# A change to a kernel

A Trainium2 kernel in Tile. Each change is traced through the code before it is run; then its result is given, and at the end why.

## The inputs

From the reference program:

~~~python
D_MODEL = 2048
BATCH = 1
SEQ = 512
DEPTH = 1
CHUNK = 64
Q_BLOCK = 128
HEAD_DIM = 64
D_MIX = D_MODEL
N_GROUPS = 4
GROUP_W = D_MIX // N_GROUPS
SB_HEADS = GROUP_W // HEAD_DIM
SB_WINDOW = 1024
DIFF_HEADS = GROUP_W // (2 * HEAD_DIM)
DIFF_WINDOW = 1024
LRU_BLOCKS = 8
LRU_BW = GROUP_W // LRU_BLOCKS
LRU_C = 8.0
LRU_CONV = 4
SC_CONV = 3
D_FF = 2 * D_MODEL
FFN_CONV = 3
N_BUCKETS = 32
MAX_DISTANCE = 128
N_IN_BLOCKS = 11
IN_COLS = N_IN_BLOCKS * GROUP_W
NORM_EPS = 1e-6
NEG_INF = -1e30
kernel_name = "hybrid_parallel_group_stream_encoder"
_drawn_inputs = setup_inputs
def setup_inputs(seed: int = 0) -> dict:
    key = jax.random.key(seed)
    ks = jax.random.split(key, 17)
    f32 = jnp.float32
    nrm = lambda k, s: jax.random.normal(k, s, dtype=f32)
    u = jax.random.uniform(ks[11], (DEPTH, GROUP_W), dtype=f32, minval=0.9, maxval=0.999)
    a0 = u ** (1.0 / LRU_C)
    return {
        "x": nrm(ks[0], (BATCH, SEQ, D_MODEL)),
        "norm_gains": 1.0 + 0.01 * nrm(ks[1], (DEPTH, 4, D_MODEL)),
        "w_in": nrm(ks[2], (DEPTH, D_MODEL, IN_COLS)) * D_MODEL ** -0.5,
        "w_out": nrm(ks[3], (DEPTH, D_MIX, D_MODEL)) * D_MIX ** -0.5,
        "rel_bias": 0.5 * nrm(ks[4], (N_BUCKETS, DIFF_HEADS)),
        "diff_lambda": 0.1 * nrm(ks[5], (DEPTH, 4, HEAD_DIM)),
        "diff_subln_g": 1.0 + 0.01 * nrm(ks[6], (DEPTH, 2 * HEAD_DIM)),
        "lru_conv_w": nrm(ks[7], (DEPTH, LRU_CONV, GROUP_W)) * LRU_CONV ** -0.5,
        "lru_conv_b": 0.01 * nrm(ks[8], (DEPTH, GROUP_W)),
        "lru_w_gate": nrm(ks[9], (DEPTH, 2, LRU_BLOCKS, LRU_BW, LRU_BW)) * LRU_BW ** -0.5,
        "lru_b_gate": 0.01 * nrm(ks[10], (DEPTH, 2, GROUP_W)),
        "lru_lambda": jnp.log(a0) - jnp.log1p(-a0),
        "sc_conv_w": nrm(ks[12], (DEPTH, SC_CONV, GROUP_W)) * SC_CONV ** -0.5,
        "ffn_w_up": nrm(ks[13], (DEPTH, D_MODEL, 2 * D_FF)) * D_MODEL ** -0.5,
        "ffn_conv_w": nrm(ks[14], (DEPTH, FFN_CONV, 2 * D_FF)) * FFN_CONV ** -0.5,
        "ffn_w_down": nrm(ks[15], (DEPTH, D_FF, D_MODEL)) * D_FF ** -0.5,
    }
def setup_inputs(seed=0):
    import zlib
    import numpy as np
    out = dict(_drawn_inputs(seed))
    spreads = {}
    factors = {'norm_gains': 3.023,
     'diff_subln_g': 64.0,
     'lru_conv_b': 15.893,
     'lru_b_gate': 64.0,
     'diff_lambda': 2.903}
    for name, (base, spread) in spreads.items():
        noise = np.random.default_rng([zlib.crc32(name.encode()), seed]).standard_normal(out[name].shape)
        drawn = base * np.exp(spread * noise) if base else spread * noise
        out[name] = __import__('jax').numpy.asarray(drawn.astype(out[name].dtype))
    for name, factor in factors.items():
        out[name] = (out[name] * factor).astype(out[name].dtype)
    return out
~~~

## The kernel

This version passes the check below. Parts that the changes do not touch are left out, as marked.

~~~python
from contextlib import ExitStack
import numpy as np
import concourse.bass as bass
import concourse.tile as tile
from concourse import mybir
from concourse._compat import with_exitstack
F32 = mybir.dt.float32
F32R = mybir.dt.float32r
AF = mybir.ActivationFunctionType
ALU = mybir.AluOpType
PSUM = bass.MemoryType.PSUM
DRAM = bass.MemoryType.DRAM
P = 128
S = 512
D = 2048
KT = D // P
FF = 2 * D
EPS = 1e-6
ALL = slice(0, S)
HALVES = (slice(0, S // 2), slice(S // 2, S))
NEG = -1e30
LAM_INIT = 0.8 - 0.6
PC = {}
_n = 0
for _name, _w in (("g", 64), ("lru_w", 16), ("lru_b", 4), ("b_gate", 8), ("lam", 4), ("sc_w", 12),
                  ("ffn_w", 192), ("sub_g", 1), ("dl", 256), ("rel", 4)):
    PC[_name] = _n
    _n += _w
NPAR = _n
CI, CT, C1, CJ, CH = 0, 128, 256, 384, 512
NCON = CH + 640
KB = {0: (0, 512), 1: (512, 384), 3: (896, 128), 2: (1024, 256)}
BANKS = ((0, 512, (0,)), (512, 512, (1, 3)), (1024, 256, (2,)))
@with_exitstack
# ... lines 35 to 40 stand in the diff
    big = ctx.enter_context(tc.tile_pool(name="big", bufs=16))
    dram = ctx.enter_context(tc.tile_pool(name="dram", bufs=1, space=DRAM))
    mm = ctx.enter_context(tc.tile_pool(name="mm", bufs=4, space=PSUM))
    pa = ctx.enter_context(tc.tile_pool(name="pa", bufs=4, space=PSUM))
    def mm_tile():
        return mm.tile([P, S], F32, name="mm")
# ... lines 47 to 53 stand in the diff
    ident = con[:, CI:CI + P]
    ones = con[:, C1:C1 + P]
    flip = con[:, CJ:CJ + P]
    def pc(name, i=0):
# ... lines 58 to 107 stand in the diff
            V.tensor_tensor(out=lo, in0=src, in1=hi.bitcast(F32), op=ALU.subtract)
        else:
            A.activation(out=hi, in_=src, func=AF.Copy, scale=scale)
            V.scalar_tensor_tensor(out=lo, in0=src, scalar=scale, in1=hi.bitcast(F32),
                                   op0=ALU.mult, op1=ALU.subtract)
    def rstd_of(ss, n, dst, tmp):
        w = dst.shape[-1]
        v = tmp()[:, 0:w]
        V.tensor_scalar(out=v, in0=ss, scalar1=1.0 / n, scalar2=EPS, op0=ALU.mult, op1=ALU.add)
        y = tmp()[:, 0:w]
        A.activation(out=y, in_=ss, func=AF.Ln, scale=1.0 / n, bias=eps)
        A.activation(out=y, in_=y, func=AF.Exp, scale=-0.5)
        V.tensor_tensor(out=v, in0=v, in1=y, op=ALU.mult)
        V.tensor_tensor(out=v, in0=v, in1=y, op=ALU.mult)
        V.tensor_scalar(out=v, in0=v, scalar1=-0.5, scalar2=1.5, op0=ALU.mult, op1=ALU.add)
        V.tensor_tensor(out=dst, in0=v, in1=y, op=ALU.mult)
    held_back = []
# ... lines 125 to 131 stand in the diff
                tc.add_manual_dep(ins.ins, i.name, mybir.DependencyInfo(
                    mybir.DependencyClass.NoSync, mybir.DependencyReason.DATA), reason="table sets")
        return ins
    act_h = [act.tile([P, S], F32R, name=f"ah{k}") for k in range(KT)]
    act_l = [act.tile([P, S], F32R, name=f"al{k}") for k in range(KT)]
    natural = list(range(KT))
    y_d = [dram.tile([P, S], F32, name=f"y_d{k}") for k in range(KT)]
    x1_d = [dram.tile([P, 4, S], F32, name=f"x1_d{q}") for q in range(4)]
    f_d = dram.tile([4, 640], F32, name="f_d")
    with ExitStack() as ph:
        t2p = ph.enter_context(tc.tile_pool(name="t2p", bufs=8))
        t5p = ph.enter_context(tc.tile_pool(name="t5p", bufs=6))
        ph1 = ph.enter_context(tc.tile_pool(name="ph1", bufs=1))
        sm = ph.enter_context(tc.tile_pool(name="sm", bufs=4))
        def t2(dt=F32):
            return t2p.tile([P, S], dt, name="t2")
        def t515():
            return t2p.tile([P, 515], F32, name="t515", bufs=2)
        def t5(dt=F32):
            return t5p.tile([P, 1280], dt, name="t5")
        def big_tile(dt=F32):
            return big.tile([P, S], dt, name="big")
        ssum = ph1.tile([P, S], F32, name="ssum")
# ... lines 155 to 163 stand in the diff
                    A.activation(out=sq, in_=xr[:, kk], func=AF.Square)
                    if c + kk == 0:
                        G.tensor_copy(out=ssum, in_=sq)
                    else:
                        G.tensor_tensor(out=ssum, in0=ssum, in1=sq, op=ALU.add)
        wg = ph1.tile([P, 8, P], F32, name="wg")
        tri_r = const.tile([P, P], F32R, name="tri_r")
        ones_r = const.tile([P, P], F32R, name="ones_r")
        rstd0 = ph1.tile([P, S], F32, name="rstd0")
        rstd0q = ph1.tile([P, S], F32, name="rstd0q")
        rcol = ph1.tile([P, 4], F32, name="rcol")
        def load_consts():
            nc.sync.dma_start(out=par[:, 64:NPAR], in_=params[:, 64:NPAR])
            nc.sync.dma_start(out=con, in_=consts[:, 0:CH])
            nc.sync.dma_start(out=wg, in_=wgate)
# ... lines 179 to 204 stand in the diff
            nc.sync.dma_start(out=y_d[k], in_=y)
        def lru_group(pair, before=None):
            xs, gs = {}, {}
            def evac(u, ps):
                b = 2 * pair + u // 2
                if u % 2 == 0:
                    xs[b] = t515()
                    V.memset(xs[b][:, 0:3], 0.0)
                    mul_rstd(xs[b][:, 3:515], ps)
                else:
                    gs[b] = big_tile()
                    mul_rstd(gs[b], ps)
            in_group(pair, evac, before=before)
            return xs, gs
        lru0 = lru_group(0, first)
        negb = ph1.tile([P, 8], F32, name="negb")
        V.tensor_scalar(out=negb, in0=par[:, PC["b_gate"]:PC["b_gate"] + 8], scalar1=-1.0, scalar2=0.0,
                        op0=ALU.mult, op1=ALU.add)
# ... lines 223 to 229 left out
        V.scalar_tensor_tensor(out=la_e, in0=lam_ap, scalar=-1.0, in1=lam_ap, op0=ALU.mult, op1=ALU.max)
        A.activation(out=la_e, in_=la_e, func=AF.Exp, scale=-1.0)
        V.tensor_scalar(out=la_s, in0=la_e, scalar1=2.0, scalar2=0.0, op0=ALU.add, op1=ALU.add)
        V.reciprocal(out=la_s, in_=la_s)
        V.tensor_tensor(out=la_s, in0=la_s, in1=la_e, op=ALU.mult)
        V.tensor_tensor(out=la_q, in0=la_s, in1=la_s, op=ALU.mult)
# ... lines 236 to 239 left out
        V.tensor_tensor(out=la_m, in0=la_m, in1=la_s, op=ALU.mult)
        V.tensor_scalar(out=la_e, in0=lam_ap, scalar1=-1.0, scalar2=0.0, op0=ALU.mult, op1=ALU.max)
        V.scalar_tensor_tensor(out=sp8, in0=la_m, scalar=2.0, in1=la_e, op0=ALU.mult, op1=ALU.add)
        V.tensor_scalar(out=sp8, in0=sp8, scalar1=8.0, scalar2=0.0, op0=ALU.mult, op1=ALU.add)
        V.tensor_scalar(out=nsp8, in0=sp8, scalar1=-1.0, scalar2=0.0, op0=ALU.mult, op1=ALU.add)
# ... lines 245 to 247 left out
        for i in range(2):
            V.tensor_tensor(out=lmp[:, i * 64:(i + 1) * 64], in0=par[:, dl + 128 * i:dl + 128 * i + 64],
                            in1=par[:, dl + 128 * i + 64:dl + 128 * i + 128], op=ALU.mult)
            V.reduce_sum(out=lm[:, i:i + 1], in_=lmp[:, i * 64:(i + 1) * 64], axis=mybir.AxisListType.X)
        A.activation(out=lm, in_=lm, func=AF.Exp)
        lam = ph1.tile([P, 1], F32, name="lam")
        V.scalar_tensor_tensor(out=lam, in0=lm[:, 0:1], scalar=LAM_INIT, in1=lm[:, 1:2],
                               op0=ALU.add, op1=ALU.subtract)
# ... lines 256 to 276 stand in the diff
                    T.matmul(ps, lhsT=wg[:, gi * 4 + b, :], rhs=xc, start=True, stop=True)
                    e = big_tile()
                    order_act(A.activation(out=e, in_=ps, func=AF.Exp, scale=-1.0,
                                           bias=negb[:, gi * 4 + b:gi * 4 + b + 1]))
                    V.tensor_scalar(out=e, in0=e, scalar1=1.0, scalar2=0.0, op0=ALU.add, op1=ALU.add)
                    V.reciprocal(out=e, in_=e)
                    sig.append(e)
                a = big_tile()
                A.activation(out=a, in_=sig[0], func=AF.Exp, scale=nsp8[:, b:b + 1])
                th = sig[0]
                A.activation(out=th, in_=sig[0], func=AF.Tanh, scale=sp8[:, b:b + 1])
                V.tensor_tensor(out=xc, in0=xc, in1=sig[1], op=ALU.mult)
                a2 = sig[1]
# ... lines 290 to 305 stand in the diff
                mul_rstd(t, ps, rstd0q if u % 2 == 0 else rstd0)
                dst.setdefault(u // 2, []).append(t)
            in_group(g, evac)
        def v_group(g, dst):
            def evac(u, ps):
# ... lines 311 to 386 stand in the diff
                    rows = slice(64 * m, 64 * m + 64)
                    lg = pa_tile()
                    T.matmul(lg[:, 0:w], lhsT=q[rows, i * P:(i + 1) * P], rhs=k[rows, 0:w], start=True, stop=True)
                    pt = t2()
                    mx = sm.tile([P, 4], F32, name="mx")
                    V.tensor_tensor_reduce(out=pt[:, 0:w], in0=lg[:, 0:w], in1=TT[h][:, 512 - w:512], scale=1.0,
# ... lines 393 to 399 stand in the diff
                V.tensor_tensor(out=rs[1][:, 3:4], in0=rs[1][:, 3:4], in1=lam, op=ALU.mult)
                V.tensor_scalar(out=p[1][:, 0:w], in0=p[1][:, 0:w], scalar1=rs[1][:, 3:4], scalar2=0.0,
# ... lines 402 to 457 stand in the diff
            t = t2()
            V.tensor_scalar(out=t, in0=cb[:, 1:513], scalar1=pc("sc_w", 3 * b), scalar2=0.0,
                            op0=ALU.mult, op1=ALU.add)
            for j in (1, 2):
# ... lines 462 to 468 stand in the diff
                if kind == "c":
                    t = t515()
                    V.memset(t[:, 0:3], 0.0)
                    mul_rstd(t[:, 3:515], ps)
                else:
                    t = big_tile()
                    mul_rstd(t, ps)
                sc[(kind, b)] = t
            in_group(8 + gi, evac, Y_ORDER if gi == 2 else natural)
            done = [b for b in range(4) if all((kd, b) in sc for kd in "cxb")]
            for b in done:
# ... lines 480 to 485 stand in the diff
        ph2 = ph.enter_context(tc.tile_pool(name="ph2", bufs=1))
        def t2(dt=F32):
# ... lines 488 to 498 stand in the diff
                self.acc = ph2.tile([P, S // 2], F32, name="ss", bufs=4)
            def add(self, src):
                sq = t1()
                A.activation(out=sq, in_=src, func=AF.Square)
                if self.n == 0:
                    self.first = sq
# ... lines 505 to 525 stand in the diff
                m = mg[k][:, ts]
                V.tensor_tensor(out=m, in0=m, in1=rstd1[:, ts], op=ALU.mult)
                V.tensor_tensor(out=x1, in0=x1, in1=m, op=ALU.add)
# ... lines 529 to 551 stand in the diff
            ub, conv = {}, {}
            def evac(half, u, ps, ts):
                if ts.start == 0:
                    ub[half, u] = ffp.tile([P, 514], F32, name="ub", bufs=5)
                    V.memset(ub[half, u][:, 0:2], 0.0)
                t = ub[half, u]
                V.tensor_tensor(out=t[:, 2 + ts.start:2 + ts.stop], in0=ps, in1=rstd2[:, ts], op=ALU.mult)
                if ts.stop < S:
                    return
                ch = 3 * (half * 32 + 4 * j + u)
                y = t2()
                V.tensor_scalar(out=y, in0=t[:, 0:512], scalar1=pc("ffn_w", ch), scalar2=0.0,
                                op0=ALU.mult, op1=ALU.add)
                for i in (1, 2):
                    V.scalar_tensor_tensor(out=y, in0=t[:, i:i + 512], scalar=pc("ffn_w", ch + i), in1=y,
                                           op0=ALU.mult, op1=ALU.add)
                if half == 0:
                    A.activation(out=y, in_=y, func=AF.Gelu_apprx_tanh)
                    conv[u] = y
                else:
                    V.tensor_tensor(out=y, in0=y, in1=conv[u], op=ALU.mult)
                    split(y, gh[:, u], gl[:, u])
# ... lines 574 to 581 left out
        acc = [None] * KT
        ss3 = [SumSq(), SumSq()]
        def down_group(j, g, ts, hf=None):
            def evac(u, ps):
                k = 4 * g + u
                if j == 0:
                    acc[k] = big.tile([P, S], F32, name="big")
# ... lines 589 to 602 stand in the diff
                                       op0=ALU.mult, op1=ALU.mult)
                (G if k % 8 < 5 else V).tensor_tensor(out=t, in0=t, in1=x1s[k][:, ts], op=ALU.add)
                nc.sync.dma_start(out=out[hf, k], in_=t)
        up(0)
        for j in range(NJ - 1):
            up(j + 1)
            for g in range(4):
                down_group(j, g, ALL)
        x1s = [act.tile([P, S], F32, name=f"ah{k}") for k in range(KT)]
        for k in range(KT):
            nc.sync.dma_start(out=x1s[k], in_=x1_d[k // 4][:, k % 4])
# ... lines 614 to 620 stand in the diff
    (("x", 1), ("b", 1), ("c", 2), ("x", 2)),
    (("b", 2), ("c", 3), ("x", 3), ("b", 3)),
)
def _buckets():
# ... lines 625 to 627 left out
    rel = np.arange(-511, 129)
    out = np.zeros(rel.shape, np.int64)
    for first, b in starts:
# ... lines 631 to 647 left out
def _layout(x, norm_gains, w_in, w_out, rel_bias, diff_lambda, diff_subln_g, lru_conv_w, lru_conv_b,
            lru_w_gate, lru_b_gate, lru_lambda, sc_conv_w, ffn_w_up, ffn_conv_w, ffn_w_down):
    cols = lambda a: np.asarray(a).reshape(-1, P).T
    par = np.zeros((P, NPAR), np.float32)
# ... lines 652 to 655 left out
    put("lru_w", taps(lru_conv_w[0]))
# ... lines 657 to 663 left out
    put("rel", rel_bias)
    wg = np.zeros((P, 8, P), np.float32)
    for g in range(2):
        for n in range(8):
            r = 64 * (n % 2)
            wg[r:r + 64, g * 4 + n // 2, r:r + 64] = lru_w_gate[0, g, n]
# ... lines 670 to 677 stand in the diff
    win[10] = win[10][y_pairs]
    nat = lambda n: [tuple(range(4 * i, 4 * i + 4)) for i in range(n)]
    dn = _chunks(ffn_w_down[0], nat(4))
    return {
        "xT": np.ascontiguousarray(x[0].T).reshape(KT, P, S),
        "params": par,
        "consts": _constants(),
# ... lines 685 to 690 left out
def kernel(**inputs):
# ... lines 692 to 696 left out
    for name, a in named.items():
        arrays[f"in_{name}_dram"] = a
        args.append(nc.dram_tensor(f"in_{name}_dram", a.shape, mybir.dt.from_np(a.dtype), kind="ExternalInput").ap())
    args.append(nc.dram_tensor("out_0_dram", (2, KT, P, S // 2), F32, kind="ExternalOutput").ap())
# ... lines 701 to 705 left out
~~~

## The check

Each version is built for the chip and then run in the instruction-level simulator with its race detector on. The run must end, and the outputs must be finite and agree with the reference within bounds. A version can fail by a data race, a semaphore race, a deadlock, NaN or inf, wrong values, a read of memory that it has not written, or a refusal by the build. The simulator fills memory that was never written with NaN and refuses most reads of bytes that still belong to an earlier tile. Tile gives a tile its slot at its first write; tiles of one tag take their slots in the order in which the code first writes them, while other ready work may be reordered; a deadlock over slots is found when the kernel is built.

## Change 1, to the kernel above

~~~diff
--- before.py
+++ after.py
@@ -35,6 +35,7 @@
 def trunk(ctx: ExitStack, tc: tile.TileContext, xT, params, consts, wgate, w_in, w_out, w_up, w_dn, out):
     nc = tc.nc
     V, A, G, T = nc.vector, nc.scalar, nc.gpsimd, nc.tensor
+    ctx.enter_context(tc.manual_schedule(engines={mybir.EngineType.PE}))
     const = ctx.enter_context(tc.tile_pool(name="const", bufs=1))
     act = ctx.enter_context(tc.tile_pool(name="act", bufs=1))
     wp = ctx.enter_context(tc.tile_pool(name="wp", bufs=3))
@@ -47,7 +48,8 @@
     def pa_tile():
         return pa.tile([P, S], F32, name="pa")
     par = const.tile([P, NPAR], F32, name="par")
-    nc.sync.dma_start(out=par[:, 0:64], in_=params[:, 0:64])
+    with tc.high_priority():
+        nc.sync.dma_start(out=par[:, 0:64], in_=params[:, 0:64])
     con = const.tile([P, CH], F32, name="con")
     eps = const.tile([P, 1], F32, name="eps")
     V.memset(eps, EPS)
@@ -58,50 +60,56 @@
         return par[:, PC[name] + i:PC[name] + i + 1]
     def gain(i, k):
         return pc("g", i * KT + k)
-    def chunk(src):
+    def chunk(src, pieces=1):
         with tc.high_priority():
             raw = wp.tile([P, 2, S], F32, name="w_raw")
-            nc.sync.dma_start(out=raw, in_=src)
             hi = wp.tile([P, 2, S], F32R, name="w_hi")
             lo = wp.tile([P, 2, S], F32R, name="w_lo")
-            A.copy(out=hi, in_=raw)
-            V.tensor_tensor(out=lo, in0=raw, in1=hi.bitcast(F32), op=ALU.subtract)
+            for i in range(pieces):
+                sl = slice(2 * i // pieces, 2 * (i + 1) // pieces)
+                nc.sync.dma_start(out=raw[:, sl], in_=src[:, sl])
+                A.copy(out=hi[:, sl], in_=raw[:, sl])
+                V.tensor_tensor(out=lo[:, sl], in0=raw[:, sl], in1=hi[:, sl].bitcast(F32), op=ALU.subtract)
         return hi, lo
+    beside = {}
+    clock = [0]
+    def at(block, fn):
+        assert block >= clock[0], (block, clock[0])
+        beside.setdefault(block, []).append(fn)
+    def tick():
+        clock[0] += 1
+        for fn in beside.pop(clock[0], ()):
+            fn()
+    def flush():
+        while beside:
+            tick()
     def matmul3(ps, sh, sl, mh, ml, first, last):
         T.matmul(ps, lhsT=sh, rhs=mh, start=first, stop=False)
         T.matmul(ps, lhsT=sh, rhs=ml, start=False, stop=False)
         T.matmul(ps, lhsT=sl, rhs=mh, start=False, stop=last)
-    def group(chunks, hi, lo, order, evac, pool_tile=mm_tile, ts=ALL, before=None):
+    def group(chunks, hi, lo, order, evac, pool_tile=mm_tile, ts=ALL, before=None, tokens_out=False):
         n = len(chunks)
         w = ts.stop - ts.start
         pss = [pool_tile()[:, 0:w] for _ in range(4)]
         for c in range(n):
             if before is not None:
                 before(c)
-            wh, wl = chunk(chunks[c])
-            for u in range(4):
+            fine = before is not None and c == 0
+            wh, wl = chunk(chunks[c], 2 if fine else 1)
+            for u, kk in ([(u, kk) for kk in range(2) for u in range(4)] if fine else
+                          [(u, kk) for u in range(4) for kk in range(2)]):
                 us = slice(u * P, (u + 1) * P)
-                for kk in range(2):
-                    k = order[2 * c + kk]
-                    matmul3(pss[u], wh[:, kk, us], wl[:, kk, us], hi[k][:, ts], lo[k][:, ts],
-                            c == 0 and kk == 0, c == n - 1 and kk == 1)
-                if c == n - 1:
+                k = order[2 * c + kk]
+                first, last = c == 0 and kk == 0, c == n - 1 and kk == 1
+                if tokens_out:
+                    matmul3(pss[u], hi[k][:, us], lo[k][:, us], wh[:, kk], wl[:, kk], first, last)
+                else:
+                    matmul3(pss[u], wh[:, kk, us], wl[:, kk, us], hi[k][:, ts], lo[k][:, ts], first, last)
+                if last:
                     with tc.high_priority():
                         evac(u, pss[u])
-    def group_n(chunks, hi, lo, order, evac):
-        n = len(chunks)
-        pss = [mm_tile() for _ in range(4)]
-        for c in range(n):
-            wh, wl = chunk(chunks[c])
-            for u in range(4):
-                us = slice(u * P, (u + 1) * P)
-                for kk in range(2):
-                    k = order[2 * c + kk]
-                    matmul3(pss[u], hi[k][:, us], lo[k][:, us], wh[:, kk], wl[:, kk],
-                            c == 0 and kk == 0, c == n - 1 and kk == 1)
-                if c == n - 1:
-                    with tc.high_priority():
-                        evac(u, pss[u])
+                if kk == 1:
+                    tick()
     def split(src, hi, lo, scale=None):
         if scale is None:
             A.copy(out=hi, in_=src)
@@ -125,7 +133,7 @@
     def traced():
         return len(nc.cur_bb.bb.instructions)
     def after_act(mark):
-        held_back[:] = [i for i in list(nc.cur_bb.bb.instructions)[mark:] if i.engine == mybir.EngineType.Activation]
+        held_back[:] = [i for i in list(nc.cur_bb.bb.instructions)[mark:] if type(i).__name__ == "InstActivation"]
     def order_act(ins):
         for i in held_back:
             if i.name != ins.ins.name:
@@ -155,9 +163,12 @@
         def load_x(c):
             with tc.high_priority():
                 xr = t5()[:, 0:2 * S].rearrange("p (k t) -> p k t", k=2)
-                nc.sync.dma_start(out=xr, in_=xT[2 * c:2 * c + 2].rearrange("k p t -> p k t"))
+                if c > 0:
+                    nc.sync.dma_start(out=xr, in_=xT[2 * c:2 * c + 2].rearrange("k p t -> p k t"))
                 for kk in range(2):
                     k = 2 * c + kk
+                    if c == 0:
+                        nc.sync.dma_start(out=xr[:, kk], in_=xT[k])
                     split(xr[:, kk], act_h[k], act_l[k], gain(0, k))
                 for kk in range(2):
                     sq = t2()
@@ -179,26 +190,26 @@
             A.copy(out=tri_r, in_=con[:, CT:CT + P])
             A.copy(out=ones_r, in_=ones)
         def norm0():
+            ps = pa_tile()
+            T.matmul(ps, lhsT=ones, rhs=ssum, start=True, stop=True)
             with tc.high_priority():
-                ps = pa_tile()
-                T.matmul(ps, lhsT=ones, rhs=ssum, start=True, stop=True)
                 rstd_of(ps, D, rstd0, t2)
-                V.tensor_scalar(out=rstd0q, in0=rstd0, scalar1=0.125, scalar2=0.0, op0=ALU.mult, op1=ALU.add)
-                ps = pa_tile()
-                for tb in range(4):
-                    T.matmul(ps[:, tb:tb + 1], lhsT=rstd0[:, tb * P:(tb + 1) * P], rhs=ident[:, 0:1],
-                             start=True, stop=True)
-                V.tensor_copy(out=rcol, in_=ps[:, 0:4])
+            V.tensor_scalar(out=rstd0q, in0=rstd0, scalar1=0.125, scalar2=0.0, op0=ALU.mult, op1=ALU.add)
+        def norm0_columns():
+            ps = pa_tile()
+            for tb in range(4):
+                T.matmul(ps[:, tb:tb + 1], lhsT=rstd0[:, tb * P:(tb + 1) * P], rhs=ident[:, 0:1],
+                         start=True, stop=True)
+            V.tensor_copy(out=rcol, in_=ps[:, 0:4])
         def first(c):
-            load_x(c)
+            for n in ((0, 1) if c == 0 else (c + 1,) if c < 7 else ()):
+                load_x(n)
             if c == 2:
                 load_consts()
-            if c == 7:
-                norm0()
+        at(28, norm0)
+        at(50, norm0_columns)
         def in_group(g, evac, order=natural, **kw):
             group([w_in[g, c] for c in range(8)], act_h, act_l, order, evac, **kw)
-        def in_group_n(g, evac):
-            group_n([w_in[g, c] for c in range(8)], act_h, act_l, natural, evac)
         def mul_rstd(dst, ps, r=None):
             V.tensor_tensor(out=dst, in0=ps, in1=rstd0 if r is None else r, op=ALU.mult)
         def store_y(k, y):
@@ -256,21 +267,26 @@
         gsub = ph1.tile([P, 1], F32, name="gsub")
         V.tensor_scalar(out=gsub, in0=pc("sub_g"), scalar1=1.0 - LAM_INIT, scalar2=0.0,
                         op0=ALU.mult, op1=ALU.add)
-        for pair in range(2):
-            xs, gs = lru0 if pair == 0 else lru_group(1)
+        def lru(pair, xs, gs):
+            t0 = clock[0]
             mark = traced()
-            for b in (2 * pair, 2 * pair + 1):
-                A.activation(out=gs[b], in_=gs[b], func=AF.Gelu_apprx_tanh)
-            after_act(mark)
             keep = {}
-            for b in (2 * pair, 2 * pair + 1):
-                xb = xs[b]
-                xc = t2()
-                V.tensor_scalar(out=xc, in0=xb[:, 0:512], scalar1=pc("lru_w", 4 * b), scalar2=pc("lru_b", b),
-                                op0=ALU.mult, op1=ALU.add)
-                for j in range(1, 4):
-                    V.scalar_tensor_tensor(out=xc, in0=xb[:, j:j + 512], scalar=pc("lru_w", 4 * b + j), in1=xc,
-                                           op0=ALU.mult, op1=ALU.add)
+            blocks = (2 * pair, 2 * pair + 1)
+            def conv():
+                for b in blocks:
+                    order_act(A.activation(out=gs[b], in_=gs[b], func=AF.Gelu_apprx_tanh))
+                after_act(mark)
+                for b in blocks:
+                    xb = xs[b]
+                    xc = t2()
+                    V.tensor_scalar(out=xc, in0=xb[:, 0:512], scalar1=pc("lru_w", 4 * b), scalar2=pc("lru_b", b),
+                                    op0=ALU.mult, op1=ALU.add)
+                    for j in range(1, 4):
+                        V.scalar_tensor_tensor(out=xc, in0=xb[:, j:j + 512], scalar=pc("lru_w", 4 * b + j), in1=xc,
+                                               op0=ALU.mult, op1=ALU.add)
+                    keep[b] = xc
+            def gates(b):
+                xc = keep[b]
                 sig = []
                 for gi in range(2):
                     ps = pa_tile()
@@ -290,16 +306,35 @@
                 V.tensor_tensor(out=a2, in0=a, in1=a, op=ALU.mult)
                 V.scalar_tensor_tensor(out=a2, in0=a2, scalar=1.0, in1=th, op0=ALU.add, op1=ALU.mult)
                 keep[b] = (a, a2, xc)
-            after_act(mark)
-            for b in (2 * pair, 2 * pair + 1):
-                a, a2, xc = keep[b]
-                order_act(A.activation(out=a2, in_=a2, func=AF.Sqrt))
-                V.tensor_tensor(out=xc, in0=xc, in1=a2, op=ALU.mult)
-                V.tensor_tensor_scan(out=a, data0=a, data1=xc, initial=0.0, op0=ALU.mult, op1=ALU.add)
-                y = t2()
-                V.tensor_tensor(out=y, in0=a, in1=gs[b], op=ALU.mult)
-                store_y(8 + b, y)
-            after_act(mark)
+            def scan():
+                after_act(mark)
+                for b in blocks:
+                    a, a2, xc = keep[b]
+                    order_act(A.activation(out=a2, in_=a2, func=AF.Sqrt))
+                    V.tensor_tensor(out=xc, in0=xc, in1=a2, op=ALU.mult)
+                    V.tensor_tensor_scan(out=a, data0=a, data1=xc, initial=0.0, op0=ALU.mult, op1=ALU.add)
+                    y = t2()
+                    V.tensor_tensor(out=y, in0=a, in1=gs[b], op=ALU.mult)
+                    store_y(8 + b, y)
+                after_act(mark)
+            at(t0 + 1, conv)
+            at(t0 + 6, lambda: gates(blocks[0]))
+            at(t0 + 10, lambda: gates(blocks[1]))
+            at(t0 + 16, scan)
+        lru(0, *lru0)
+        lru(1, *lru_group(1))
+        TT = [ph1.tile([P, S], F32, name=f"TT{h}") for h in range(4)]
+        def bias_values():
+            onehot = t5()[0:32, 0:640]
+            nc.sync.dma_start(out=onehot, in_=consts[0:32, CH:CH + 640])
+            fb = t5()[0:4, 0:640]
+            for c0, cw in ((0, 512), (512, 128)):
+                ps = pa_tile()
+                T.matmul(ps[0:4, 0:cw], lhsT=par[0:32, PC["rel"]:PC["rel"] + 4], rhs=onehot[:, c0:c0 + cw],
+                         start=True, stop=True)
+                V.tensor_copy(out=fb[:, c0:c0 + cw], in_=ps[0:4, 0:cw])
+            nc.sync.dma_start(out=f_d, in_=fb)
+        at(clock[0] + 26, bias_values)
         def qk_group(g, dst):
             def evac(u, ps):
                 t = big_tile()
@@ -311,76 +346,103 @@
                 t = big_tile()
                 A.activation(out=t, in_=ps, func=AF.Copy, scale=rcol[:, u:u + 1])
                 dst.append(t)
-            in_group_n(g, evac)
-        def stick(pr, q, k, vs):
-            o = pa_tile()
-            for e in range(2):
-                rows = slice(64 * e, 64 * e + 64)
-                h = 2 * pr + e
-                na, sp, ls = t5(), t5(), t5()
-                pz = []
-                for c0, cw, kbs in BANKS:
-                    z = pa_tile()
-                    for kb in kbs:
-                        off, w = KB[kb]
-                        T.matmul(z[:, off - c0:off - c0 + w], lhsT=k[rows, kb * P:(kb + 1) * P],
-                                 rhs=q[rows, kb * P:512], start=kb == kbs[0], stop=kb == kbs[-1])
-                    cs = slice(c0, c0 + cw)
+            in_group(g, evac, tokens_out=True)
+        def stick(t0, pr, e, q, k, vs):
+            rows = slice(64 * e, 64 * e + 64)
+            h = 2 * pr + e
+            st = {}
+            def mask(t, kb):
+                off = KB[kb][0]
+                G.affine_select(out=t[:, off:off + P], in_=t[:, off:off + P], pattern=[[1, P]],
+                                compare_op=ALU.is_gt, fill=0.0, base=0, channel_multiplier=-1)
+            def logits(bank):
+                c0, cw, kbs = BANKS[bank]
+                if not st:
+                    for n in ("na", "sp", "ls"):
+                        st[n] = t5()
+                    st["sh"], st["sl"] = t5(F32R), t5(F32R)
+                na, sp, ls, sh, sl = (st[n] for n in ("na", "sp", "ls", "sh", "sl"))
+                z = pa_tile()
+                for kb in kbs:
+                    off, w = KB[kb]
+                    T.matmul(z[:, off - c0:off - c0 + w], lhsT=k[rows, kb * P:(kb + 1) * P],
+                             rhs=q[rows, kb * P:512], start=kb == kbs[0], stop=kb == kbs[-1])
+                cs = slice(c0, c0 + cw)
+                with tc.issue_after(pre[0].ins):
                     A.activation(out=na[:, cs], in_=z[:, 0:cw], func=AF.Abs)
                     A.activation(out=na[:, cs], in_=na[:, cs], func=AF.Exp, scale=-1.0)
                     A.activation(out=na[:, cs], in_=na[:, cs], func=AF.Ln, bias=1.0)
-                    V.scalar_tensor_tensor(out=sp[:, cs], in0=z[:, 0:cw], scalar=0.0, in1=na[:, cs],
-                                           op0=ALU.max, op1=ALU.add)
-                    V.scalar_tensor_tensor(out=ls[:, cs], in0=z[:, 0:cw], scalar=0.0, in1=na[:, cs],
-                                           op0=ALU.min, op1=ALU.subtract)
-                for kb in range(4):
-                    off = KB[kb][0]
-                    G.affine_select(out=sp[:, off:off + P], in_=sp[:, off:off + P], pattern=[[1, P]],
-                                    compare_op=ALU.is_gt, fill=0.0, base=0, channel_multiplier=-1)
-                sh, sl = t5(F32R), t5(F32R)
-                A.copy(out=sh, in_=sp)
-                V.tensor_tensor(out=sl, in0=sp, in1=sh.bitcast(F32), op=ALU.subtract)
-                for c0, cw, kbs in BANKS:
-                    cum = pa_tile()
-                    todo = []
-                    for kb in kbs:
-                        off, w = KB[kb]
-                        for part in (sh, sl):
-                            todo.append((off - c0, w, tri_r, part[:, off:off + w]))
-                            for k2 in range(kb + 1, 4):
-                                o2, w2 = KB[k2]
-                                todo.append((off - c0 + w - w2, w2, ones_r, part[:, o2:o2 + w2]))
-                    for n, (o0, w, st, mv) in enumerate(todo):
-                        T.matmul(cum[:, o0:o0 + w], lhsT=st, rhs=mv, start=n == 0, stop=n == len(todo) - 1)
-                    V.tensor_tensor(out=ls[:, c0:c0 + cw], in0=ls[:, c0:c0 + cw], in1=cum[:, 0:cw],
-                                    op=ALU.subtract)
-                A.activation(out=ls, in_=ls, func=AF.Exp)
-                for kb in range(4):
-                    off = KB[kb][0]
-                    G.affine_select(out=ls[:, off:off + P], in_=ls[:, off:off + P], pattern=[[1, P]],
-                                    compare_op=ALU.is_gt, fill=0.0, base=0, channel_multiplier=-1)
+                V.scalar_tensor_tensor(out=sp[:, cs], in0=z[:, 0:cw], scalar=0.0, in1=na[:, cs],
+                                       op0=ALU.max, op1=ALU.add)
+                for kb in kbs:
+                    mask(sp, kb)
+                V.scalar_tensor_tensor(out=ls[:, cs], in0=z[:, 0:cw], scalar=0.0, in1=na[:, cs],
+                                       op0=ALU.min, op1=ALU.subtract)
+                A.copy(out=sh[:, cs], in_=sp[:, cs])
+                V.tensor_tensor(out=sl[:, cs], in0=sp[:, cs], in1=sh[:, cs].bitcast(F32), op=ALU.subtract)
+            def sums(bank):
+                c0, cw, kbs = BANKS[bank]
+                cum = pa_tile()
+                todo = []
+                for kb in kbs:
+                    off, w = KB[kb]
+                    for part in (st["sh"], st["sl"]):
+                        todo.append((off - c0, w, tri_r, part[:, off:off + w]))
+                        for k2 in range(kb + 1, 4):
+                            o2, w2 = KB[k2]
+                            todo.append((off - c0 + w - w2, w2, ones_r, part[:, o2:o2 + w2]))
+                for n, (o0, w, stat, mv) in enumerate(todo):
+                    T.matmul(cum[:, o0:o0 + w], lhsT=stat, rhs=mv, start=n == 0, stop=n == len(todo) - 1)
+                ls = st["ls"][:, c0:c0 + cw]
+                V.tensor_tensor(out=ls, in0=ls, in1=cum[:, 0:cw], op=ALU.subtract)
+                with tc.issue_after(pre[0].ins):
+                    A.activation(out=ls, in_=ls, func=AF.Exp)
+                for kb in kbs:
+                    mask(st["ls"], kb)
+            def values():
+                o = pa_tile()
                 for kb in range(4):
                     off, w = KB[kb]
-                    T.matmul(o[rows, kb * P:512], lhsT=vs[kb][:, 64 * h:64 * h + 64], rhs=ls[:, off:off + w],
-                             start=kb == 0, stop=kb == 3)
-            y = t2()
-            A.copy(out=y, in_=o)
-            store_y(pr, y)
-        pre = order_act(A.preload_act_table_set("natural_log_exp_and_others"))
-        qk, vs = {}, []
-        qk_group(2, qk)
-        v_group(3, vs)
-        for pr in range(2):
-            with tc.issue_after(pre.ins):
-                stick(pr, qk[pr][0], qk[pr][1], vs)
-        qk = {}
-        qk_group(4, qk)
-        for pr in range(2):
-            with tc.issue_after(pre.ins):
-                stick(2 + pr, qk[pr][0], qk[pr][1], vs)
-        def diff(h, q, k, vd):
-            o = pa_tile()
-            for i in range(4):
+                    T.matmul(o[rows, kb * P:512], lhsT=vs[kb][:, 64 * h:64 * h + 64],
+                             rhs=st["ls"][:, off:off + w], start=kb == 0, stop=kb == 3)
+                if e == 0:
+                    ys[pr] = t2()
+                A.copy(out=ys[pr][rows], in_=o[rows])
+                if e == 1:
+                    store_y(pr, ys.pop(pr))
+            for n, bank in enumerate((1, 2, 0)):
+                at(t0 + n, lambda bank=bank: logits(bank))
+            for n, bank in enumerate((2, 1, 0)):
+                at(t0 + 6 + n, lambda bank=bank: sums(bank))
+            at(t0 + 11, values)
+        pre = []
+        def preload():
+            pre.append(order_act(A.preload_act_table_set("natural_log_exp_and_others")))
+        at(clock[0] + 22, preload)
+        ys, vs = {}, []
+        v_group(2, vs)
+        t0 = 0
+        for g, prs in ((3, (0, 1)), (4, (2, 3))):
+            qk = {}
+            qk_group(g, qk)
+            t0 = max(t0, clock[0] + 2)
+            for i, pr in enumerate(prs):
+                for e in range(2):
+                    stick(t0, pr, e, qk[i][0], qk[i][1], vs)
+                    t0 += 12
+        hks = {}
+        def bias_load(h):
+            hks[h] = t2()
+            fv = f_d[h:h + 1, 0:1]
+            nc.sync.dma_start(out=hks[h], in_=bass.AP(fv.tensor, fv.offset, [[1, P], [1, S]]))
+        def bias_flip(h):
+            ps = pa_tile()
+            T.matmul(ps, lhsT=flip, rhs=hks.pop(h), start=True, stop=True)
+            V.tensor_copy(out=TT[h], in_=ps)
+            V.memset(TT[h][0:64, 448:512], NEG)
+        def diff(t0, h, q, k, vd):
+            st = {}
+            def probs(i):
                 w = P * (i + 1)
                 p, rs = [], []
                 for m in range(2):
@@ -393,7 +455,9 @@
                                            scalar=-3.0e38, op0=ALU.add, op1=ALU.max, accum_out=mx[:, 0:1])
                     V.tensor_scalar(out=mx[:, 1:2], in0=mx[:, 0:1], scalar1=-1.0, scalar2=0.0,
                                     op0=ALU.mult, op1=ALU.add)
-                    A.activation(out=pt[:, 0:w], in_=pt[:, 0:w], func=AF.Exp, bias=mx[:, 1:2], accum_out=mx[:, 2:3])
+                    with tc.issue_after(pre[0].ins):
+                        A.activation(out=pt[:, 0:w], in_=pt[:, 0:w], func=AF.Exp, bias=mx[:, 1:2],
+                                     accum_out=mx[:, 2:3])
                     V.reciprocal(out=mx[:, 3:4], in_=mx[:, 2:3])
                     p.append(pt)
                     rs.append(mx)
@@ -402,56 +466,50 @@
                                 op0=ALU.mult, op1=ALU.add)
                 V.scalar_tensor_tensor(out=p[0][:, 0:w], in0=p[0][:, 0:w], scalar=rs[0][:, 3:4], in1=p[1][:, 0:w],
                                        op0=ALU.mult, op1=ALU.subtract)
+                st["p"] = p[0]
+            def flips(i):
+                w = P * (i + 1)
                 ps = pa_tile()
                 for kb in range(i + 1):
-                    T.transpose(out=ps[:, kb * P:(kb + 1) * P], in_=p[0][:, kb * P:(kb + 1) * P], identity=ident)
-                at = t2()
-                A.copy(out=at[:, 0:w], in_=ps[:, 0:w])
+                    T.transpose(out=ps[:, kb * P:(kb + 1) * P], in_=st["p"][:, kb * P:(kb + 1) * P], identity=ident)
+                st["at"] = t2()
+                A.copy(out=st["at"][:, 0:w], in_=ps[:, 0:w])
+            def values(i):
+                if i == 0:
+                    st["o"] = pa_tile()
                 for kb in range(i + 1):
-                    T.matmul(o[:, i * P:(i + 1) * P], lhsT=vd[kb][:, h * P:(h + 1) * P],
-                             rhs=at[:, kb * P:(kb + 1) * P], start=kb == 0, stop=kb == i)
-            ot = t2()
-            A.copy(out=ot, in_=o)
-            sq = t2()
-            A.activation(out=sq, in_=o, func=AF.Square)
-            ps = pa_tile()
-            T.matmul(ps, lhsT=ones, rhs=sq, start=True, stop=True)
-            r = sq
-            rstd_of(ps, P, r, t2)
-            V.scalar_tensor_tensor(out=ot, in0=ot, scalar=gsub, in1=r, op0=ALU.mult, op1=ALU.mult)
-            store_y(4 + h, ot)
-        onehot = t5()[0:32, 0:640]
-        nc.sync.dma_start(out=onehot, in_=consts[0:32, CH:CH + 640])
-        fb = t5()[0:4, 0:640]
-        for c0, cw in ((0, 512), (512, 128)):
-            ps = pa_tile()
-            T.matmul(ps[0:4, 0:cw], lhsT=par[0:32, PC["rel"]:PC["rel"] + 4], rhs=onehot[:, c0:c0 + cw],
-                     start=True, stop=True)
-            V.tensor_copy(out=fb[:, c0:c0 + cw], in_=ps[0:4, 0:cw])
-        nc.sync.dma_start(out=f_d, in_=fb)
-        TT = []
+                    T.matmul(st["o"][:, i * P:(i + 1) * P], lhsT=vd[kb][:, h * P:(h + 1) * P],
+                             rhs=st["at"][:, kb * P:(kb + 1) * P], start=kb == 0, stop=kb == i)
+                if i == 3:
+                    st["ot"], st["sq"] = t2(), t2()
+                    A.copy(out=st["ot"], in_=st["o"])
+                    A.activation(out=st["sq"], in_=st["o"], func=AF.Square)
+            def norm():
+                ps = pa_tile()
+                T.matmul(ps, lhsT=ones, rhs=st["sq"], start=True, stop=True)
+                with tc.issue_after(pre[0].ins):
+                    rstd_of(ps, P, st["sq"], t2)
+                V.scalar_tensor_tensor(out=st["ot"], in0=st["ot"], scalar=gsub, in1=st["sq"],
+                                       op0=ALU.mult, op1=ALU.mult)
+                store_y(4 + h, st["ot"])
+            for i in range(4):
+                at(t0 + 7 * i, lambda i=i: probs(i))
+                at(t0 + 7 * i + 5, lambda i=i: flips(i))
+                at(t0 + 7 * i + 8, lambda i=i: values(i))
+            at(t0 + 32, norm)
         for h in range(4):
-            hk = t2()
-            fv = f_d[h:h + 1, 0:1]
-            nc.sync.dma_start(out=hk, in_=bass.AP(fv.tensor, fv.offset, [[1, P], [1, S]]))
-            ps = pa_tile()
-            T.matmul(ps, lhsT=flip, rhs=hk, start=True, stop=True)
-            tt = ph1.tile([P, S], F32, name=f"TT{h}")
-            V.tensor_copy(out=tt, in_=ps)
-            V.memset(tt[0:64, 448:512], NEG)
-            TT.append(tt)
-        qk, vd = {}, []
-        qk_group(5, qk)
-        v_group(6, vd)
-        for h in range(2):
-            with tc.issue_after(pre.ins):
-                diff(h, qk[h][0], qk[h][1], vd)
-        qk = {}
-        qk_group(7, qk)
-        for h in range(2):
-            with tc.issue_after(pre.ins):
-                diff(2 + h, qk[h][0], qk[h][1], vd)
-        sc = {}
+            at(clock[0] + 4 + 2 * h, lambda h=h: bias_load(h))
+            at(clock[0] + 14 + 2 * h, lambda h=h: bias_flip(h))
+        vd = []
+        v_group(5, vd)
+        for g, hs in ((6, (0, 1)), (7, (2, 3))):
+            qk = {}
+            qk_group(g, qk)
+            t0 = max(t0, clock[0] + 2)
+            for i, h in enumerate(hs):
+                diff(t0, h, qk[i][0], qk[i][1], vd)
+                t0 += 28
+        sc, y_sc = {}, {}
         def sc_done(b):
             cb, xb, bb = sc[("c", b)], sc[("x", b)], sc[("b", b)]
             V.tensor_tensor(out=cb[:, 3:515], in0=cb[:, 3:515], in1=xb, op=ALU.mult)
@@ -462,7 +520,7 @@
                 V.scalar_tensor_tensor(out=t, in0=cb[:, 1 + j:513 + j], scalar=pc("sc_w", 3 * b + j), in1=t,
                                        op0=ALU.mult, op1=ALU.add)
             V.tensor_tensor(out=t, in0=t, in1=bb, op=ALU.mult)
-            store_y(12 + b, t)
+            y_sc[12 + b] = t
         for gi, units in enumerate(SC_ORDER):
             def evac(u, ps, units=units):
                 kind, b = units[u]
@@ -480,6 +538,15 @@
                 sc_done(b)
                 for kd in "cxb":
                     sc.pop((kd, b))
+        assert not beside
+        for k in Y_ORDER:
+            with tc.high_priority():
+                if k in y_sc:
+                    yr = y_sc[k]
+                else:
+                    yr = big_tile()
+                    nc.sync.dma_start(out=yr, in_=y_d[k])
+                split(yr, act_h[k], act_l[k])
     with ExitStack() as ph:
         t2p = ph.enter_context(tc.tile_pool(name="t2f", bufs=10))
         ffp = ph.enter_context(tc.tile_pool(name="ffp", bufs=2))
@@ -488,11 +555,6 @@
             return t2p.tile([P, S], dt, name="f2")
         def t1(dt=F32):
             return t2p.tile([P, S // 2], dt, name="f1", bufs=10)
-        for k in Y_ORDER:
-            with tc.high_priority():
-                yr = t2()
-                nc.sync.dma_start(out=yr, in_=y_d[k])
-                split(yr, act_h[k], act_l[k])
         class SumSq:
             def __init__(self):
                 self.n = 0
@@ -505,21 +567,25 @@
                 elif self.n < KT - 1:
                     G.tensor_tensor(out=self.acc, in0=self.first if self.n == 1 else self.acc, in1=sq, op=ALU.add)
                 else:
-                    self.ps = pa_tile()[:, 0:S // 2]
-                    T.matmul(self.ps, lhsT=ones, rhs=self.acc, start=True, stop=False)
-                    T.matmul(self.ps, lhsT=ones, rhs=sq, start=False, stop=True)
+                    self.last = sq
                 self.n += 1
+                return self.n == KT
+            def rstd(self, dst):
+                ps = pa_tile()[:, 0:S // 2]
+                T.matmul(ps, lhsT=ones, rhs=self.acc, start=True, stop=False)
+                T.matmul(ps, lhsT=ones, rhs=self.last, start=False, stop=True)
+                rstd_of(ps, D, dst, t1)
         rstd1 = ph2.tile([P, S], F32, name="rstd1")
         rstd2 = ph2.tile([P, S], F32, name="rstd2")
         rstd3 = ph2.tile([P, S], F32, name="rstd3")
         ss1 = [SumSq(), SumSq()]
-        mg = [big.tile([P, S], F32, name="big") for _ in range(KT)]
+        mg = {}
         xs = [ffp.tile([P, 4, S], F32, name="gh" if q % 2 == 0 else "gl") for q in range(4)]
         for q in range(4):
             nc.sync.dma_start(out=xs[q], in_=xT[4 * q:4 * q + 4].rearrange("k p t -> p k t"))
         def residual(hf):
             ts = HALVES[hf]
-            rstd_of(ss1[hf].ps, D, rstd1[:, ts], t1)
+            ss1[hf].rstd(rstd1[:, ts])
             ss2 = SumSq()
             for k in range(KT):
                 x1 = xs[k // 4][:, k % 4, ts]
@@ -529,23 +595,24 @@
                 split(x1, act_h[k][:, ts], act_l[k][:, ts], gain(2, k))
             for k in range(KT):
                 ss2.add(xs[k // 4][:, k % 4, ts])
-            rstd_of(ss2.ps, D, rstd2[:, ts], t1)
+            at(clock[0] + 40, lambda: ss2.rstd(rstd2[:, ts]))
             if hf == 1:
                 for q in range(4):
                     nc.sync.dma_start(out=x1_d[q], in_=xs[q])
         def out_group(g, hfs, ts, pool_tile):
             def evac(u, ps):
                 k = 4 * g + u
+                if k not in mg:
+                    mg[k] = big.tile([P, S], F32, name="big")
                 A.activation(out=mg[k][:, ts], in_=ps, func=AF.Copy, scale=gain(1, k))
                 for hf in hfs:
-                    ss1[hf].add(ps if len(hfs) == 1 else ps[:, HALVES[hf]])
+                    if ss1[hf].add(ps if len(hfs) == 1 else ps[:, HALVES[hf]]):
+                        at(clock[0] + 4, lambda: residual(hf))
             group([w_out[g, c] for c in range(8)], act_h, act_l, Y_ORDER, evac, pool_tile, ts)
         for g in range(3):
             out_group(g, (0, 1), ALL, mm_tile)
         out_group(3, (0,), HALVES[0], mm_tile)
-        residual(0)
         out_group(3, (1,), HALVES[1], mm_tile)
-        residual(1)
         NJ = FF // S
         Gs = {}
         def up(j):
@@ -589,14 +656,14 @@
                     A.copy(out=acc[k], in_=ps)
                 else:
                     V.tensor_tensor(out=acc[k][:, ts], in0=acc[k][:, ts], in1=ps, op=ALU.add)
-                if hf is not None:
-                    ss3[hf].add(acc[k][:, ts])
+                if hf is not None and ss3[hf].add(acc[k][:, ts]):
+                    at(clock[0] + 4, lambda: finish(hf))
             gh, gl = Gs[j]
             group([w_dn[j, g, c] for c in range(2)], gh, gl, [0, 1, 2, 3], evac,
                   mm_tile if g % 2 == 0 else pa_tile, ts)
         def finish(hf):
             ts = HALVES[hf]
-            rstd_of(ss3[hf].ps, D, rstd3[:, ts], t1)
+            ss3[hf].rstd(rstd3[:, ts])
             for k in range(KT):
                 t = acc[k][:, ts]
                 V.scalar_tensor_tensor(out=t, in0=t, scalar=gain(3, k), in1=rstd3[:, ts],
@@ -614,7 +681,7 @@
         for hf in range(2):
             for g in range(4):
                 down_group(NJ - 1, g, HALVES[hf], hf)
-            finish(hf)
+        flush()
 Y_ORDER = [8, 9, 10, 11, 0, 1, 2, 3, 4, 5, 6, 7, 12, 13, 14, 15]
 SC_ORDER = (
     (("c", 0), ("x", 0), ("b", 0), ("c", 1)),
@@ -670,8 +737,8 @@
     B = {n: 4 * i for i, n in enumerate(("sq", "sk", "sv", "dq", "dk", "dv", "lx", "lg", "b", "c", "x"))}
     two = lambda p, q, i: (B[p] + i, B[q] + i, B[p] + i + 1, B[q] + i + 1)
     four = lambda p: tuple(B[p] + i for i in range(4))
-    groups = [two("lx", "lg", 0), two("lx", "lg", 2), two("sq", "sk", 0), four("sv"), two("sq", "sk", 2),
-              two("dq", "dk", 0), four("dv"), two("dq", "dk", 2)]
+    groups = [two("lx", "lg", 0), two("lx", "lg", 2), four("sv"), two("sq", "sk", 0), two("sq", "sk", 2),
+              four("dv"), two("dq", "dk", 0), two("dq", "dk", 2)]
     groups += [tuple(B[kd] + b for kd, b in u) for u in SC_ORDER]
     win = _chunks(w_in[0], groups)
     y_pairs = [k // 2 for k in Y_ORDER[::2]]
~~~

### Trace

1. The hunks, in order.
 - `manual_schedule(engines={PE})`: the matmul queue keeps written order.
 - `par` load raised in priority. `chunk(src, pieces)`: the same tags `w_raw`, `w_hi`, `w_lo`, written in halves for the first chunk.
 - `at`/`tick`/`flush`: work deferred to a block clock, 4 ticks per chunk.
 - `group` absorbs `group_n` through `tokens_out`; `after_act` filters on `InstActivation`.
 - `load_x` runs one chunk ahead; `norm0` at block 28, `norm0_columns` at 50.
 - The LRU is split into `conv`, `gates`, `scan`; `bias_values` is deferred; `TT` tiles are declared early.
 - `stick` is per head, with five `t5` tiles; `diff` is split into `probs`, `flips`, `values`, `norm`.
 - `sc_done` keeps its `t` in `y_sc`; y loads move into phase 1 on tag `big`.
 - `SumSq.rstd`, `residual` and `finish` are deferred; `flush()` stands at the end.
 - `_layout` reorders the groups: 2 = sv, 3 = sq/sk, 5 = dv, 6 = dq/dk.

2. Clock. A group of 8 chunks gives 8·4 = 32 ticks, in the normal order at `kk == 1`. For the fine chunk the list is kk=0 u0..3, then kk=1 u0..3, so there are still 4 ticks. Groups 0 to 10 end at 32, 64, ..., 352.

3. Is `rstd0` written before its first reader? Group 0's evacs come at c = 7, u = 0..3, before ticks 29, 30, 31, 32. `evac(0)` is called after u=0's matmuls and before tick 29; tick 28 closes c=6, u=3. `norm0` at 28 needs `ssum` complete: `first(6)` loads x chunk 7 before the matmuls of c=6. All sixteen squares are traced by then, so the order holds. `load_consts` at c=2 supplies `con`. `rcol`, written at 50, is read by `v_group(2)`, whose evacs fall near 93. `rstd0q` is first used in group 3.

4. LRU timing. `lru(0, *lru0)` is called at clock 32: `conv` at 33, `gates` at 38 and 42, `scan` at 48, inside group 1. The second `lru` is called at 64: 65, 70, 74, 80. `t515` has 2 buffers. Group 1's new `t515` is written near 61, after `conv` of pair 0 has read the old ones. `mark = traced()` is taken at the call, while `conv` runs a tick later; `after_act(mark)` then collects every activation in between, those inside the group too. In `conv`, `order_act` adds edges from `held_back` to the Gelu; all are traced earlier. `scan`'s closing `after_act(mark)` holds those from `conv` on. Edges point only backwards in trace order, so they form no cycle by themselves.

5. Does `A.copy` belong to `InstActivation`? If so, chunk copies traced earlier would be held in front of a later Gelu. They precede it in the text anyway, and their matmuls are earlier, so no circular wait arises.

6. `bias_values` at 64+26 = 90 writes `f_d`. At `at(clock[0]+26)` the clock is 64, after `lru_group(1)`. `preload` is queued at 64+22 = 86, after scan at 80. `pre[0]` is first used by `logits`, later.

7. Stick clocks. `v_group(2)` ends at 96; `qk_group(3)` at 128; t0 = 130. Four heads start at 130, 142, 154, 166, each ending at +11, the last at 177. `qk_group(4)` ends at 160; t0 = max(178, 162) = 178: heads at 178, 190, 202, 214, the last `values` at 225. Each `at` is in the future when called, so the assertion holds. Does the late-bound `qk` matter? `qk[i][0]` is evaluated at the call, and so is safe.

8. Slots of `t5`: bufs 6. A head takes 5 at `logits` (first writes na, sp, ls, sh, sl). Head n+1 starts at t0+12, after `values` at t0+11. The next na takes the sixth slot; sp needs the old na, released after its last reader, `ls` of logits. In first-write order, each needs an earlier release by instructions already traced. The PE program order has `values(e)` before the next `logits`. It closes. The bias tiles at 90 take two slots and are released before 130.
 - The first-write order is na, sp, ls, sh, sl, matching the code. With `logits` in bank order 1, 2, 0, `sums` of bank 2 needs kb=2 and KB[3]; `sums(1)` needs kb=1, 3 with 2, 3; `sums(0)` needs kb=0 with 1, 2, 3. All are split in `logits` by t0+2. BANKS index 1 is kb (1,3), index 2 is (2), as required.

9. PSUM start flags in `sums`. `todo` for bank 1: kb=1 at o0=0, w=384, `tri_r` with start first. Next come the ones over kb=2 at 384−256 = 128 and kb=3 at 256, then the `sl` parts, then kb=3 at 384. The first write clears bank bits and kb=3's first write finds them clear, so it overwrites. `logits` uses the same form with start on the first kb only. `values` puts e=0 and e=1 in separate `o` tiles now, on rows 64e; kb=0 writes 512 columns, the rest add. `A.copy(out=ys[pr][rows], in_=o[rows])` reads only written rows. `ys[pr]` is `t2`, held from t0+11 to t0+23.

10. Slots of `t2`: 8, also used by others. In stick time: one y, so few. `bias_load` at clock[0]+4: the clock is 160, so 164, 166, 168, 170, and flips 174, 176, 178, 180. Four `hks` are live plus `ys` and y stores: at most 6. `tri_r` and others are const. The DRAM read of `f_d` overlaps rows by `[[1, P],[1, S]]` from row h: 128+512−1 = 639 < 640. Row h of `f_d` starts at its own offset. Tracked on the tile; the form is unchanged from the old text.

11. Diff clocks. `v_group(5)` ends at 192, `qk_group(6)` at 224. t0 = max(226, 226): after the stick loop t0 = 178+48 = 226, and 224+2 = 226. Heads at 226 and 254; t0 = 282. `qk_group(7)` ends at 256; max(282, 258) = 282: heads at 282 and 310; the last `norm` at 342, `values(3)` at 310+21+8 = 339. Phase end is 352, so `assert not beside` holds.
 - Within one head: `probs(1)` at +7 overwrites `st["p"]`; `flips(0)` ran at +5. `flips(1)` at +12 replaces `st["at"]` after `values(0)` at +8. `values(3)` at +29 versus the next head's `probs(0)` at +28: separate `st`.
 - `t2` live: pt pairs (2), `at`, the next p's, ot, sq, rstd temporaries (2), conv `t`. The p's order: pt0, pt1 of probs, at, pt0, pt1, at ... Eight slots.

12. Does `y_sc` pin `t2` slots? `sc_done` writes `t` in `t2` and keeps four until the y loop. Group 8 (256–288) gives b0 after its evac at 288; group 9 (to 320) b1; group 10 b2, b3. So b0 is held from 288 and b1 from 320; later diff allocates more `t2`. Is reuse a rotation or a free pool? The language text says slots come from a free pool, so six, then five, remain. At 310–342: pts 2, at 1, ot, sq, v, y: norm of the head at 282 runs at 314, with ot and sq from 311, while `probs(0)` of head 310 holds one p until `flips` at 315. That is 2 (b0 only at this moment: 1) + ot, sq, p, v, y = 6. Later: b0, b1, ot, sq, v, y = 6 at 342. `sc_done` b2, b3 come after 352. It fits.

13. `big` slots: 16. At 256 to 352 live: vd 4, qk of group 6 (4) and group 7 (4), plus sc x/b tiles. vs ended at 225. Group 5's evacs at ~189–192 hold vd 4; vs 4, qk3 until 177, qk4 4 until 225; group 6's evacs at ~221–224 give 4: 4+4+4+4 = 16. Only two of qk4's four are still in use after 201. Group 7's at ~253–256: vd 4 + qk6 4 + qk7 4 = 12.
 Group 8: units c0, x0, b0, c1: two big, 14 at most, freed by `sc_done`. Group 9: x1, b1, x2. Group 10: b2, x3, b3. Qk6 is free after 281. It fits.
 Around 157: vs 4, qk3 4, qk4 4, LRU done.

14. y loop: `yr = big_tile()` for 12 DRAM tiles of `y_d`, split into `act_h`; WAR against group 10's matmuls is tracked. `mg[k]` now takes `big` at its evac. The loop closes `ph` pools after, as before.

15. Phase 2. After 352, `out_group(0)`..`(2)` reach 448, the halves at 480 and 512. `ss1[0].add` returns true at k=15 in group 3 half 0, called before tick 480: `at(479+4 = 483, residual(0))`. The lambda captures `hf` in a loop of one element, hence 0. `residual(0)` then runs within half 1's group, rewriting `act_h[:, HALVES[0]]`; half 1's matmuls read HALVES[1], no overlap. `residual(1)` lands at 515, inside `up(0)`, which reads act_h over both halves! The lines of `up` that call `group` are left out. The printed `evac` keys `ub` by half with `bufs=5` and returns while `ts.stop < S`. Five slots cannot hold eight live entries, so the token halves of one `half` are consecutive. A first group on HALVES[0] spans 512–544, and its reads do not touch what `residual(1)` writes at 515. `rstd2` for half 0 comes at 483+40 = 523, before evacs at 541; half 1 at 555, before those at 573. Under that form each producer precedes its reader.

16. PE is in written order, so could a deferred `pa` matmul stand inside a group that holds all four `pa` tiles? Phase 1 groups use the default `mm_tile`. The last down groups have 8 ticks; g=3 uses `pa`, and its last `add` schedules `finish(0)` 4 ticks on, in g=0 of half 1, on `mm`. `finish(1)` runs in `flush`. For `up(0)` the pool is unseen; no printed line shows `pa`. Inside phase 1, `pa` use peaks at a diff `o` (22 ticks) plus single-use tiles: two `o`s meet only at +29..+36, plus one, within 4.

17. Values. Layout groups and callers match: `v_group(2)` sv, `qk_group(3)`/`(4)`, `v_group(5)` dv, `(6)`/`(7)`. Apart from `hf` in `out_group`, the loop variables in the lambdas are bound by default arguments. `ss` has 4 buffers for six accumulators in order; ss1's are read before ss3's first writes.

18. Forecast: no printed line leads to a failure. The riskiest access is the deferred `residual(1)` write of `act_h` against `up(0)`; the half-wise `evac` and the +4 and +40 offsets close it as far as printed. The remaining doubt is a slot deadlock through PE order.

Verdict before the run: it passes the check (chance of passing: 77 in 100).

### Result

The version passed the check.

## Why change 1 passed

A near version read memory that it had not written, or went out of bounds:

~~~text
RuntimeError: Attempt to read data for sbuf tensor rstd0_151 (id: 45) accessed memory that's uninitialized
~~~

From that version to this one:

~~~diff
--- before.py
+++ after.py
@@ -203,8 +203,9 @@
             V.tensor_copy(out=rcol, in_=ps[:, 0:4])
         def first(c):
-            load_x(c)
+            for n in ((0, 1) if c == 0 else (c + 1,) if c < 7 else ()):
+                load_x(n)
             if c == 2:
                 load_consts()
-        at(31, norm0)
+        at(28, norm0)
         at(50, norm0_columns)
         def in_group(g, evac, order=natural, **kw):
~~~

The easiest break was `rstd0`'s first reader. In group 0, chunk c = 7 calls `evac` for u = 0 before tick 29, and each evac traces `mul_rstd`, which reads `rstd0`. `at(28, norm0)` fires at the tick that closes c = 6 (7·4 = 28), so `rstd_of(ps, D, rstd0, t2)` is traced before all four evacs.

Moving it that early is sound only because `first` now loads `c + 1`: `first(6)` loads the last x chunk, so `ssum` has all sixteen squares when `norm0` reads it.

The near version has `at(31, norm0)`. Ticks 29, 30 and 31 follow the evacs of u = 0, 1 and 2, so three evacs are traced before any write of `rstd0`. The simulator's message names `rstd0_151` as read uninitialized, which is that order. The message does not name the reading instruction; the evac multiply is likely.

With `load_x(c)` kept, 28 alone would have left the last chunk out of `ssum` (not run).

The deciding rule comes from code and message: a read traced before its only write has no producer to wait on.

On a chip. No chip run of this version is shown, and a pass in the simulator leaves that open.

The trace in hindsight. The forecast was right. Step 3 decided it: evacs before ticks 29 to 32, `norm0` at 28, `first(6)` completing `ssum`.

False: step 12, "so six, then five, remain": of 8 slots, seven, then six remain. Step 13, "qk4 4 until 225" and "4+4+4+4 = 16": `q` and `k` are read only in `logits`, last at 214+2 = 216, so 221–224 holds vs, vd and group 6's four, 12; likewise qk3 ends at 168, not "177". Also in step 13, "qk3 4" around 157 is two, since the first pair's `q` and `k` are last read at 142+2 = 144, and "vd 4 + qk6 4 + qk7 4 = 12" is 10, since the head at 226 reads its `q` and `k` last in `probs(3)` at 226+21 = 247. Step 16, "two `o`s meet only at +29..+36": the old `o` is last read at +29, the next first written at +36, so they never meet.

Step 15 rests on the left-out lines of `up`, step 5 on a guess. The result settles both in the checker, and the slot-deadlock doubt.

To carry over. When a producer is moved to a block clock, count the tick at which the first evac that reads its tile is traced, and check that the producer's own inputs are complete at the earlier tick.
